# A change to a kernel

A Trainium2 kernel in Tile for eight cores. Each change is traced through the code before it is run; then its result is given, and at the end why.

## The inputs

From the reference program:

~~~python
D_MODEL = 1024
BATCH = 1
SEQ = 2048
DEPTH = 1
CHUNK = 64
HEAD_DIM = 64
FOX_HEADS = 8
SWA_HEADS = 8
SWA_KV_HEADS = 2
WINDOW = 128
WINDOW_CHUNKS = WINDOW // CHUNK
Q_BLOCK = 128
FOX_WIDTH = FOX_HEADS * HEAD_DIM
SWA_WIDTH = SWA_HEADS * HEAD_DIM
SWA_KV_WIDTH = SWA_KV_HEADS * HEAD_DIM
SPLIT_SIZES = (FOX_WIDTH, FOX_WIDTH, FOX_WIDTH, FOX_HEADS, FOX_WIDTH,
               SWA_WIDTH, SWA_KV_WIDTH, SWA_KV_WIDTH, SWA_WIDTH,
               D_MODEL, D_MODEL)
D_IN = sum(SPLIT_SIZES)
EPS = 1e-6
NEG_INF = -1e30
kernel_name = "hybrid_fox_swa_gated_block"
_drawn_inputs = setup_float32
def setup_float32(seed: int = 0) -> dict:
    key = jax.random.key(0)
    ks = jax.random.split(key, 16)
    f32 = jnp.float32
    nrm = lambda k, shape, s: jax.random.normal(k, shape, f32) * s
    return {
        "x": nrm(ks[0], (BATCH, SEQ, D_MODEL), 1.0),
        "c": nrm(ks[1], (BATCH, D_MODEL), 1.0),
        "w_ada": nrm(ks[2], (DEPTH, D_MODEL, 3 * D_MODEL), 0.5 * D_MODEL ** -0.5),
        "b_ada": nrm(ks[3], (DEPTH, 3 * D_MODEL), 0.01),
        "norm_g": 1.0 + nrm(ks[4], (DEPTH, D_MODEL), 0.02),
        "w_in": nrm(ks[5], (DEPTH, D_MODEL, D_IN), D_MODEL ** -0.5),
        "b_forget": jax.random.uniform(ks[6], (DEPTH, FOX_HEADS), f32, 1.0, 4.0),
        "fox_q_g": 1.0 + nrm(ks[7], (DEPTH, HEAD_DIM), 0.02),
        "fox_k_g": 1.0 + nrm(ks[8], (DEPTH, HEAD_DIM), 0.02),
        "w_o_fox": nrm(ks[9], (DEPTH, FOX_WIDTH, D_MODEL), FOX_WIDTH ** -0.5),
        "swa_q_g": 1.0 + nrm(ks[10], (DEPTH, HEAD_DIM), 0.02),
        "swa_k_g": 1.0 + nrm(ks[11], (DEPTH, HEAD_DIM), 0.02),
        "swa_sinks": nrm(ks[12], (DEPTH, SWA_HEADS), 0.5),
        "w_o_swa": nrm(ks[13], (DEPTH, SWA_WIDTH, D_MODEL), SWA_WIDTH ** -0.5),
        "w_out": nrm(ks[14], (DEPTH, D_MODEL, D_MODEL), D_MODEL ** -0.5),
    }
def setup_float32(seed=0):
    import zlib
    import numpy as np
    out = dict(_drawn_inputs(seed))
    spreads = {}
    factors = {'b_ada': 8.0,
     'norm_g': 8.0,
     'fox_q_g': 8.0,
     'fox_k_g': 8.0,
     'swa_q_g': 8.0,
     'swa_k_g': 8.0,
     'swa_sinks': 8.0}
    for name, (base, spread) in spreads.items():
        noise = np.random.default_rng([zlib.crc32(name.encode()), seed]).standard_normal(out[name].shape)
        drawn = base * np.exp(spread * noise) if base else spread * noise
        out[name] = __import__('jax').numpy.asarray(drawn.astype(out[name].dtype))
    for name, factor in factors.items():
        out[name] = (out[name] * factor).astype(out[name].dtype)
    return out
def setup_inputs():
    return {k: jnp.asarray(v).astype(jnp.bfloat16) for k, v in setup_float32(0).items()}
~~~

## The kernel

This version passes the check below.

~~~python
import numpy as np
from contextlib import ExitStack
import concourse.bass as bass
from concourse import mybir
from concourse.expressions import smax
from concourse.libnrt import (
    PhysicalAddress,
    get_dma_mask_from_physical,
    logical_to_physical_core_id,
)
F32 = mybir.dt.float32
F16 = mybir.dt.float16
BF16 = mybir.dt.bfloat16
AF = mybir.ActivationFunctionType
ALU = mybir.AluOpType
AX = mybir.AxisListType
EPS = 1e-6
NEG = -1e30
ALL = [list(range(8))]
def input_shard_spec():
    ranks = ("core_a", "core_b", "hbm")
    return {"c": (None, ranks), "w_ada": (None, ranks, None)}
def bc(ap, dim, n):
    shp = list(ap.shape)
    shp[dim] = n
    return ap.broadcast_to(shp)
def run_all(gen):
    for _ in gen:
        pass
def merge(*gens):
    st = [[g, n, 0] for g, n in gens]
    tot = max(n for _, n in gens)
    for i in range(tot):
        for s in st:
            while s[0] is not None and s[2] * tot < (i + 1) * s[1]:
                s[2] += 1
                if next(s[0], "end") == "end":
                    s[0] = None
        yield
    for s in st:
        if s[0] is not None:
            for _ in s[0]:
                yield
def kernel(tc, ins, outs):
    nc = tc.nc
    x, c, w_ada, b_ada, norm_g = ins["x"], ins["c"], ins["w_ada"], ins["b_ada"], ins["norm_g"]
    w_in, b_forget = ins["w_in"], ins["b_forget"]
    w_o_fox, w_o_swa, w_out = ins["w_o_fox"], ins["w_o_swa"], ins["w_out"]
    out = outs[0]
    mm = nc.tensor.matmul
    act = nc.scalar.activation
    V = nc.vector
    G = nc.gpsimd
    pq = np.arange(128)
    alibi = np.zeros((128, 4, 128), np.float32)
    for j in range(4):
        head = 2 * j + pq // 64
        slope = 2.0 ** (-(head + 1.0))
        dist = np.abs(64 + (pq % 64)[:, None] - np.arange(128)[None, :])
        alibi[:, j, :] = -slope[:, None] * dist
    alibi_c = nc.inline_tensor(alibi.reshape(128, 512), name="c_alibi")
    hflag = np.zeros((8, 64), np.float32)
    hflag[0, :] = NEG
    hflag_c = nc.inline_tensor(hflag, name="c_hflag")
    sel = np.zeros((8, 16, 2), np.float32)
    for r in range(8):
        for s in range(2):
            sel[r, s * 8 + r, s] = 1.0
    sel_c = nc.inline_tensor(sel.reshape(128, 2), name="c_sel")
    pid = nc.partition_id()
    es = ExitStack()
    with es:
        E = es.enter_context
        cp = E(tc.sbuf_pool(name="cp", bufs=1))
        ps_mm = E(tc.psum_pool(name="ps_mm", bufs=2))
        ps_t = E(tc.psum_pool(name="ps_t", bufs=1))
        ps_a = E(tc.psum_pool(name="ps_a", bufs=2))
        ps_b = E(tc.psum_pool(name="ps_b", bufs=2))
        ps_y = E(tc.psum_pool(name="ps_y", bufs=1))
        arena = E(tc.sbuf_pool(name="arena", bufs=1))
        def bankA():
            return ps_a.tile([128, 512], F32, name="bA")
        def bankB():
            return ps_b.tile([128, 512], F32, name="bB")
        def bankM():
            return ps_mm.tile([128, 512], F32, name="mm")
        def bankT():
            return ps_t.tile([128, 1024], F16, name="pt")
        ada_rcv = cp.tile([24, 8, 128], F16, name="ada_rcv")
        lf_rcv = cp.tile([16, 8, 256], F16, name="lf_rcv")
        rcvf = cp.tile([128, 8, 6, 128], F16, name="rcvf")
        ya_rcv = [cp.tile([64, 8, 128], F16, name=f"ya_rcv{s}") for s in range(2)]
        cc1 = tc.collective(
            replica_groups=ALL, shared_outs=[ada_rcv[:], lf_rcv[:], rcvf[0:64]], sems=3)
        cc = cc1.__enter__()
        ep_es = ExitStack()
        ep = ep_es.enter_context(tc.sbuf_pool(name="ep", bufs=1))
        sqp = ep_es.enter_context(tc.sbuf_pool(name="sqp", bufs=2))
        stg = ep.tile([64, 8, 6, 128], F16, name="stg")
        ccol = ep.tile([128, 1], BF16, name="ccol")
        wada = ep.tile([128, 3072], BF16, name="wada")
        xo = cp.tile([128, 2, 1024], BF16, name="xo")
        xh = ep.tile([128, 1024], BF16, name="xh")
        sm = ep.tile([32, 128], BF16, name="sm")
        sm2 = ep.tile([97, 64], BF16, name="sm2")
        bfb = cp.tile([128, 8], BF16, name="bfb")
        w_f = cp.tile([128, 8, 8], BF16, name="w_f")
        wfx = arena.tile([128, 8, 4, 512], BF16, name="wfx", offset=0)
        w_swa = arena.tile([128, 8, 768], BF16, name="w_swa", offset=32768)
        w_zb = arena.tile([128, 8, 512], BF16, name="w_zb", offset=45056)
        w_ga = cp.tile([128, 8, 1024], BF16, name="w_ga")
        w_gb = cp.tile([128, 8, 1024], BF16, name="w_gb")
        xr = x[0]
        wiv = w_in[0].rearrange("(k p) n -> p k n", p=128)
        SP = nc.sync
        AQ = nc.scalar
        ms = es.enter_context(ExitStack())
        ET = mybir.EngineType
        ms.enter_context(tc.manual_schedule(engines={ET.SP, ET.PE, ET.DVE, ET.Activation}))
        AQ.dma_start(out=ccol[:], in_=c[0:1, :].rearrange("o p -> p o"))
        AQ.dma_start(out=wada[:], in_=w_ada[0])
        nc.scalar.preload_act_table_set("natural_log_exp_and_others")
        AQ.dma_start(out=sm[0:24, :], in_=b_ada[0].rearrange("(r p) -> r p", p=128))
        AQ.dma_start(out=sm[24:32, :], in_=norm_g[0].rearrange("(r p) -> r p", p=128))
        SP.dma_start(out=xo[:], in_=xr.rearrange("(s t) d -> t s d", s=2)[bass.ds(pid * 128, 128)])
        SP.dma_start(out=wfx[:, :, 1, 0:256], in_=wiv[:, :, 0:256])
        SP.dma_start(out=w_f[:], in_=wiv[:, :, 1536:1544])
        V.memset(sm2[:], 0.0)
        epsb = cp.tile([128, 1], F32, name="epsb")
        V.memset(epsb[:], EPS)
        id32 = cp.tile([128, 128], F32, name="id32")
        G.memset(id32[:], 1.0)
        G.affine_select(out=id32[:], in_=id32[:], pattern=[[1, 128]], compare_op=ALU.is_equal, fill=0.0, base=0, channel_multiplier=-1)
        id16 = cp.tile([128, 128], F16, name="id16")
        V.tensor_copy(id16[:], id32[:])
        idb = cp.tile([128, 128], BF16, name="idb")
        V.tensor_copy(idb[:], id32[:])
        ones_t = cp.tile([128, 128], F32, name="ones_t")
        tri_t = cp.tile([128, 128], F32, name="tri_t")
        cm_t = cp.tile([128, 128], F32, name="cm_t")
        nmk = cp.tile([128, 128], BF16, name="nmk")
        G.memset(ones_t[:], 1.0)
        G.affine_select(out=tri_t[:], in_=ones_t[:], pattern=[[1, 128]], compare_op=ALU.is_ge, fill=0.0, base=0, channel_multiplier=-1)
        G.memset(nmk[:], 0.0)
        G.affine_select(out=nmk[:], in_=nmk[:], pattern=[[1, 128]], compare_op=ALU.is_ge, fill=NEG, base=0, channel_multiplier=-1)
        G.memset(cm_t[:], 0.0)
        G.affine_select(out=cm_t[:], in_=cm_t[:], pattern=[[-1, 128]], compare_op=ALU.is_ge, fill=NEG, base=0, channel_multiplier=1)
        G.dma_start(out=bfb[:], in_=bc(b_forget[0:1, :], 0, 128))
        for i, nm in enumerate(["fox_q_g", "fox_k_g", "swa_q_g", "swa_k_g"]):
            G.dma_start(out=sm2[32 * i:32 * i + 1, :], in_=ins[nm][:, :])
        qv = rcvf[:].rearrange("d r (w s) t -> d w s r t", s=2)
        zer = cp.tile([128, 16], F32, name="zer")
        V.memset(zer[:], 0.0)
        vf = cp.tile([128, 16, 66], F16, name="vf")
        V.memset(vf[:, :, 64:66], 2.0)
        zz = cp.tile([128, 128], F16, name="zz")
        V.memset(zz[:], 0.0)
        mxs = cp.tile([128, 16, 5], F32, name="mxs")
        V.memset(mxs[:], -3.0e38)
        sce = ep.tile([128, 2], F32, name="sce")
        sc = ep.tile([128, 1], F16, name="sc")
        V.tensor_scalar_max(sce[:, 0:1], ccol[:], -80.0)
        act(sce[:, 1:2], sce[:, 0:1], AF.Exp, scale=-1.0)
        V.tensor_scalar_add(sce[:, 1:2], sce[:, 1:2], 1.0)
        V.reciprocal(sce[:, 1:2], sce[:, 1:2])
        V.tensor_mul(sc[:], sce[:, 1:2], ccol[:])
        pc = bankM()
        for j in range(24):
            mm(pc[:, j:j + 1], lhsT=wada[:, j * 128:(j + 1) * 128], rhs=sc[:], start=True, stop=True)
        acol = ep.tile([128, 24], F32, name="acol")
        V.tensor_copy(acol[:], pc[:, 0:24])
        pr_ = bankM()
        nc.tensor.transpose(pr_[0:24, 0:128], acol[:], id32[:])
        arow = ep.tile([24, 128], F16, name="arow")
        V.tensor_copy(arow[:], pr_[0:24, 0:128])
        i0 = cc.remote_dma_broadcast_einops(ada_rcv[:], arow[:], remote_sem=cc.sems[0], repeat="R p f -> S p R f")
        cc.wait_inc(cc.sems[0], i0, acquire=[ada_rcv[:]])
        for s in range(2):
            G.memset(qv[64:128, 0, s], 0.0)
            G.memset(qv[64:128, 1, s], 0.0)
            G.memset(qv[64:67, 0, s], 1.0)
            G.memset(qv[64:65, 0, s], 1024.0)
            G.memset(qv[96:98, 1, s], -1.0)
            G.memset(qv[96:97, 1, s], -1024.0)
        V.tensor_copy(wfx[0:1, 0, 1, 256:257], arow[0:1, 0:1])
        SP.dma_start(out=wfx[:, :, 1, 256:512], in_=wiv[:, :, 256:512])
        SP.dma_start(out=wfx[:, :, 2, :], in_=wiv[:, :, 512:1024])
        V.tensor_copy(xh[0:1, 0:1], arow[0:1, 0:1])
        V.tensor_copy(xh[64:65, 0:1], arow[0:1, 0:1])
        SP.dma_start(out=xh[0:64, :], in_=xr[bass.ds(smax(pid * 128 - 64, 0), 64), :])
        SP.dma_start(out=xh[64:128, :], in_=xr[bass.ds(pid * 128 + 960, 64), :])
        SP.dma_start(out=wfx[:, :, 0, :], in_=wiv[:, :, 1024:1536])
        SP.dma_start(out=w_swa[:], in_=wiv[:, :, 2056:2824])
        self_ = cp.tile([16, 2], F32, name="self_")
        selt = cp.tile([16, 2], F16, name="selt")
        SP.dma_start(out=self_[:], in_=sel_c[bass.ds(pid * 16, 16), :])
        sinkb = cp.tile([128, 4], BF16, name="sinkb")
        skv = ins["swa_sinks"].rearrange("o (j t) -> o t j", t=2)
        for hf in range(2):
            SP.dma_start(out=sinkb[hf * 64:(hf + 1) * 64, :], in_=bc(skv[0:1, hf, :], 0, 64))
        hm = cp.tile([128, 64], F32, name="hm")
        SP.dma_start(out=hm[:], in_=bc(hflag_c[bass.ds(pid, 1), :], 0, 128))
        alibi_t = cp.tile([128, 4, 128], F32, name="alibi_t")
        SP.dma_start(out=alibi_t[:], in_=alibi_c[:, :].rearrange("p (j k) -> p j k", j=4))
        SP.dma_start(out=wfx[:, :, 3, :], in_=wiv[:, :, 1544:2056])
        ssq = cp.tile([128, 3], F32, name="ssq")
        rst = cp.tile([128, 3], F32, name="rst")
        xn = ep.tile([128, 3, 1024], F16, name="xn")
        xT = ep.tile([128, 2, 8, 128], F16, name="xT")
        xTf = xT[:].rearrange("p s k t -> p (s k t)")
        act(xTf[:, 0:1024], xo[:, 0, :], AF.Square, accum_out=ssq[:, 0:1])
        V.tensor_tensor_reduce(out=xTf[:, 1024:2048], in0=xo[:, 1, :], in1=xo[:, 1, :], scale=1.0, scalar=0.0,
                               op0=ALU.mult, op1=ALU.add, accum_out=ssq[:, 1:2])
        pxs = []
        for s in range(2):
            act(rst[:, s:s + 1], ssq[:, s:s + 1], AF.Ln, scale=1.0 / 1024, bias=epsb[:])
            act(rst[:, s:s + 1], rst[:, s:s + 1], AF.Exp, scale=-0.5)
            V.tensor_scalar_mul(xn[:, s, :], xo[:, s, :], rst[:, s:s + 1])
            pxs.append((bankA, bankB)[s]()[:].bitcast(F16))
            for k in range(8):
                nc.tensor.transpose(pxs[s][:, k * 128:(k + 1) * 128], xn[:, s, k * 128:(k + 1) * 128], id16[:])
        smT = cp.tile([128, 32], F32, name="smT")
        pt = bankT()[:].bitcast(BF16)
        nc.tensor.transpose(pt[:, 0:32], sm[:, :], idb[0:32, 0:32])
        V.tensor_copy(smT[:], pt[:, 0:32])
        pb = bankM()
        for r in range(8):
            mm(pb[:, 0:24], lhsT=ada_rcv[:, r, :], rhs=id16[0:24, 0:24], start=(r == 0), stop=(r == 7))
        ada = cp.tile([128, 24], F32, name="ada")
        V.tensor_add(ada[:], pb[:, 0:24], smT[:, 0:24])
        am = cp.tile([128, 8], F32, name="am")
        V.scalar_tensor_tensor(out=am[:], in0=ada[:, 8:16], scalar=1.0, in1=smT[:, 24:32], op0=ALU.add, op1=ALU.mult)
        hT = cp.tile([128, 8, 384], F16, name="hT")
        for k in range(8):
            V.tensor_scalar(hT[:, k, 0:128], pxs[0][:, k * 128:(k + 1) * 128], am[:, k:k + 1], ada[:, k:k + 1], op0=ALU.mult, op1=ALU.add)
            act(hT[:, k, 128:256], pxs[1][:, k * 128:(k + 1) * 128], AF.Identity, scale=am[:, k:k + 1], bias=ada[:, k:k + 1])
        pt = bankT()[:].bitcast(BF16)
        nc.tensor.transpose(pt[0:64, 0:97], sm2[:, :], idb[0:97, 0:97])
        gT = cp.tile([64, 4], F32, name="gT")
        V.tensor_copy(gT[:], pt[0:64, 0:128].rearrange("p (i o) -> p i o", o=32)[:, :, 0])
        gfx = cp.tile([64, 1], F32, name="gfx")
        V.scalar_tensor_tensor(out=gfx[:], in0=gT[:, 0:1], scalar=0.125, in1=gT[:, 1:2], op0=ALU.mult, op1=ALU.mult)
        gsw = cp.tile([64, 1], F32, name="gsw")
        V.scalar_tensor_tensor(out=gsw[:], in0=gT[:, 2:3], scalar=0.125, in1=gT[:, 3:4], op0=ALU.mult, op1=ALU.mult)
        g16 = cp.tile([128, 8], F16, name="g16")
        V.tensor_scalar_mul(g16[:], ada[:, 16:24], 0.5)
        ms.close()
        ms.enter_context(tc.manual_schedule(engines={ET.SP}))
        qkn = ep.tile([128, 4, 512], F16, name="qkn")
        def tok_proj(bank, s, wv, parts=1):
            pq_ = bank()
            n = 512 // parts
            for q in range(parts):
                for k in range(8):
                    mm(pq_[:, q * n:(q + 1) * n], lhsT=hT[:, k, s * 128:(s + 1) * 128], rhs=wv(k)[:, q * n:(q + 1) * n], start=(k == 0), stop=(k == 7))
            return pq_
        def tok_sq(pq_):
            sq = sqp.tile([128, 512], F32, name="sq")
            act(sq[:], pq_[:], AF.Square)
            ss = ep.tile([128, 2, 8], F32, name="ss", bufs=2)
            V.tensor_reduce(ss[:, 0, :], sq[:].rearrange("p (g d) -> p g d", d=64), AX.X, ALU.add)
            act(ss[:, 1, :], ss[:, 0, :], AF.Ln, scale=1.0 / 64, bias=epsb[:])
            act(ss[:, 1, :], ss[:, 1, :], AF.Exp, scale=-0.5)
            return ss
        def tok_norm(dst, pq_, ss):
            V.tensor_mul(dst.rearrange("p (h d) -> p h d", d=64), pq_[:].rearrange("p (h d) -> p h d", d=64),
                         bc(ss[:, 1, :].unsqueeze(2), 2, 64))
        def qk_trans(s, w):
            pt = bankT()
            for j in range(4):
                nc.tensor.transpose(pt[:, j * 128:(j + 1) * 128], qkn[:, 2 * s + w, j * 128:(j + 1) * 128], id16[:])
            hv = stg[:].rearrange("d (j e) w t -> d j e w t", e=2)
            for e in range(2):
                o = hv[:, :, e, 2 * w + s, :]
                i = pt[e * 64:(e + 1) * 64, 0:512].rearrange("p (j t) -> p j t", j=4)
                if e == 1:
                    act(o, i, AF.Copy, scale=(gfx[:] if w == 1 else 1.0))
                elif w == 1:
                    V.tensor_scalar_mul(o, i, gfx[:])
                else:
                    V.tensor_copy(o, i)
        def v_bank(f2):
            pv = bankM()
            for f in range(2):
                for k in range(8):
                    mm(pv[:, f * 256:(f + 1) * 256], lhsT=wfx[:, k, 0, (2 * f2 + f) * 128:(2 * f2 + f + 1) * 128], rhs=hT[:, k, 0:256],
                       start=(k == 0), stop=(k == 7))
            pvv = pv[:].rearrange("p (f s t) -> p f s t", f=2, s=2)
            hv = stg[:].rearrange("d (f e) w t -> d f e w t", e=2)
            nc.scalar.copy(hv[:, 2 * f2:2 * f2 + 2, 0, 4:6, :], pvv[0:64])
            V.tensor_copy(hv[:, 2 * f2:2 * f2 + 2, 1, 4:6, :], pvv[64:128])
        wq = lambda k: wfx[:, k, 1, :]
        wk = lambda k: wfx[:, k, 2, :]
        pq0 = tok_proj(bankA, 0, wq, 2)
        pq1 = tok_proj(bankB, 1, wq, 1)
        ssq0 = tok_sq(pq0)
        pf = bankM()
        for s in range(2):
            for k in range(8):
                mm(pf[:, s * 8:(s + 1) * 8], lhsT=hT[:, k, s * 128:(s + 1) * 128], rhs=w_f[:, k, :], start=(k == 0), stop=(k == 7))
        tok_norm(qkn[:, 0, :], pq0, ssq0)
        fm = ep.tile([128, 2, 8], F32, name="fm")
        lf = ep.tile([128, 2, 8], F32, name="lf")
        V.tensor_add(fm[:], pf[:, 0:16].rearrange("p (s h) -> p s h", s=2), bc(bfb[:].unsqueeze(1), 1, 2))
        act(lf[:], fm[:], AF.Abs)
        act(lf[:], lf[:], AF.Exp, scale=-1.0)
        act(lf[:], lf[:], AF.Ln, bias=1.0)
        V.scalar_tensor_tensor(out=lf[:], in0=fm[:], scalar=0.0, in1=lf[:], op0=ALU.min, op1=ALU.subtract)
        pk0 = tok_proj(bankA, 0, wk)
        ssq1 = tok_sq(pq1)
        tok_norm(qkn[:, 2, :], pq1, ssq1)
        plt = bankM()
        nc.tensor.transpose(plt[0:16, 0:128], lf[:].rearrange("p s h -> p (s h)"), id32[:])
        lrow = ep.tile([16, 256], F16, name="lrow")
        V.tensor_copy(lrow[:, 0:128], plt[0:16, 0:128])
        V.tensor_sub(lrow[:, 128:256], plt[0:16, 0:128], lrow[:, 0:128])
        il = cc.remote_dma_broadcast_einops(lf_rcv[:], lrow[:], remote_sem=cc.sems[1], repeat="R p f -> S p R f")
        ssk0 = tok_sq(pk0)
        qk_trans(0, 0)
        tok_norm(qkn[:, 1, :], pk0, ssk0)
        pk1 = tok_proj(bankB, 1, wk)
        ssk1 = tok_sq(pk1)
        qk_trans(1, 0)
        tok_norm(qkn[:, 3, :], pk1, ssk1)
        act(xn[:, 2, :], xh[:], AF.Square, accum_out=ssq[:, 2:3])
        act(rst[:, 2:3], ssq[:, 2:3], AF.Ln, scale=1.0 / 1024, bias=epsb[:])
        act(rst[:, 2:3], rst[:, 2:3], AF.Exp, scale=-0.5)
        V.tensor_scalar_mul(xn[:, 2, :], xh[:], rst[:, 2:3])
        v_bank(0)
        qk_trans(0, 1)
        ph = bankA()[:].bitcast(F16)
        for k in range(8):
            nc.tensor.transpose(ph[:, k * 128:(k + 1) * 128], xn[:, 2, k * 128:(k + 1) * 128], id16[:])
        v_bank(1)
        qk_trans(1, 1)
        i1 = cc.remote_dma_broadcast_einops(
            rcvf[0:64].rearrange("d r w t -> d r (w t)"), stg[:].rearrange("d r w t -> d r (w t)"),
            remote_sem=cc.sems[2], rearrange="R d S x -> S d R x")
        cc.wait_inc(cc.sems[1], il, acquire=[lf_rcv[:]])
        cc.wait_inc(cc.sems[2], i1, acquire=[rcvf[0:64]])
        V.tensor_copy(w_zb[0:1, 0, 0:1], stg[0:1, 7, 3, 127:128])
        SP.dma_start(out=w_zb[:], in_=wiv[:, :, 2824:3336])
        SP.dma_start(out=w_ga[:], in_=wiv[:, :, 3336:4360])
        SP.dma_start(out=w_gb[:], in_=wiv[:, :, 4360:5384])
        QTs = cp.tile([64, 4, 8, 64], F16, name="QTs")
        KTs = cp.tile([64, 2, 2, 192], F16, name="KTs")
        vw = cp.tile([128, 4, 128], F16, name="vw")
        qsn = cp.tile([128, 2, 512], F16, name="qsn")
        ksn = cp.tile([128, 3, 128], F16, name="ksn")
        ws = lambda k: w_swa[:, k, 0:512]
        pqs = [tok_proj(bankB, 0, ws), tok_proj(bankA, 1, ws)]
        for k in range(8):
            V.tensor_scalar(hT[:, k, 256:384], ph[:, k * 128:(k + 1) * 128], am[:, k:k + 1], ada[:, k:k + 1], op0=ALU.mult, op1=ALU.add)
            if k == 3:
                sss = [tok_sq(pqs[0])]
        sss.append(tok_sq(pqs[1]))
        for s in range(2):
            tok_norm(qsn[:, s, :], pqs[s], sss[s])
        V.tensor_copy(selt[:], self_[:])
        pF = bankB()
        for r in range(8):
            for hl in range(2):
                mm(pF[:, 64:80].rearrange("p (s r) -> p r s", s=2)[:, r, :], lhsT=lf_rcv[:, r, hl * 128:(hl + 1) * 128], rhs=selt[:],
                   start=(hl == 0), stop=(hl == 1))
        lfh = cp.tile([128, 16], F32, name="lfh")
        V.tensor_copy(lfh[:], pF[:, 64:80])
        pk1, pk2 = bankB(), bankA()
        pks = [pk1[:, 0:256], pk1[:, 256:512], pk2[:, 0:256]]
        for i in range(3):
            for k in range(8):
                mm(pks[i], lhsT=hT[:, k, i * 128:(i + 1) * 128], rhs=w_swa[:, k, 512:768], start=(k == 0), stop=(k == 7))
        sqk = ep.tile([128, 3, 128], F32, name="sqk")
        ssk = ep.tile([128, 2, 6], F32, name="ssk")
        act(sqk[:, 0:2, :], pk1[:].rearrange("p (i n) -> p i n", i=2)[:, :, 0:128], AF.Square)
        act(sqk[:, 2, :], pk2[:, 0:128], AF.Square)
        V.tensor_reduce(ssk[:, 0, :], sqk[:].rearrange("p i (g d) -> p (i g) d", d=64), AX.X, ALU.add)
        act(ssk[:, 1, :], ssk[:, 0, :], AF.Ln, scale=1.0 / 64, bias=epsb[:])
        act(ssk[:, 1, :], ssk[:, 1, :], AF.Exp, scale=-0.5)
        for i in range(3):
            V.tensor_mul(ksn[:, i, :].rearrange("p (g d) -> p g d", d=64), pks[i][:, 0:128].rearrange("p (g d) -> p g d", d=64),
                         bc(ssk[:, 1, 2 * i:2 * i + 2].unsqueeze(2), 2, 64))
        for s in range(2):
            nc.scalar.mul(vw[0:64, 2 * s, :], pk2[s * 64:(s + 1) * 64, 128:256], 0.5)
            nc.scalar.mul(vw[64:128, 2 * s, :], pks[s][0:64, 128:256], 0.5)
            nc.scalar.mul(vw[:, 2 * s + 1, :], pks[s][:, 128:256], 0.5)
        def k_trans():
            pt = bankT()
            for i in range(3):
                nc.tensor.transpose(pt[:, i * 128:(i + 1) * 128], ksn[:, i, :], id16[:])
            for g in range(2):
                V.tensor_scalar_mul(KTs[:, g, :, 64:192], pt[g * 64:(g + 1) * 64, 0:256].rearrange("p (s t) -> p s t", s=2), gsw[:])
                V.tensor_scalar_mul(KTs[:, g, :, 0:64], pt[g * 64:(g + 1) * 64, 256:384].rearrange("p (s t) -> p s t", s=2), gsw[:])
        def q_trans(s):
            pt = bankT()
            for j in range(4):
                nc.tensor.transpose(pt[:, j * 128:(j + 1) * 128], qsn[:, s, j * 128:(j + 1) * 128], id16[:])
            for hf in range(2):
                o = QTs[:, 2 * s:2 * s + 2, :, :].rearrange("p c (j t) q -> p t j c q", t=2)[:, hf]
                i = pt[hf * 64:(hf + 1) * 64, 0:512].rearrange("p (j c q) -> p j c q", j=4, c=2)
                (V.tensor_copy if hf == 0 else nc.scalar.copy)(o, i)
        sz = [cp.tile([128, 4, 256], F16, name=f"sz{i}") for i in range(2)]
        def z_units(which, pool, nm):
            for f2 in range(2):
                pz = bankM()
                for f in range(2):
                    ff = 2 * f2 + f
                    for k in range(8):
                        w = wfx[:, k, 3, ff * 128:(ff + 1) * 128] if which == 0 else w_zb[:, k, ff * 128:(ff + 1) * 128]
                        mm(pz[:, f * 256:(f + 1) * 256], lhsT=w, rhs=hT[:, k, 0:256], start=(k == 0), stop=(k == 7))
                    if f == 1:
                        zt = pool.tile([128, 512], F32, name=nm)
                        act(zt[:], pz[:], AF.Tanh, scale=0.5)
                        V.scalar_tensor_tensor(out=sz[which][:, 2 * f2:2 * f2 + 2, :].rearrange("p f t -> p (f t)"), in0=zt[:], scalar=1.0, in1=pz[:],
                                               op0=ALU.add, op1=ALU.mult)
                    yield
        mm(pF[:, 0:16], lhsT=tri_t[:], rhs=lfh[:], start=True, stop=True)
        mm(pF[:, 16:32], lhsT=ones_t[:], rhs=lfh[:], start=True, stop=True)
        tot = cp.tile([128, 16], F32, name="tot")
        inc = cp.tile([128, 16], F32, name="inc")
        V.tensor_copy(tot[:], pF[:, 16:32])
        V.tensor_tensor_scan(inc[:], tot[:], zer[:], 0.0, ALU.add, ALU.add)
        V.tensor_sub(inc[:], inc[:], tot[:])
        nF = cp.tile([128, 16], F32, name="nF")
        fs = cp.tile([128, 16, 3], F16, name="fs")
        V.scalar_tensor_tensor(out=nF[:], in0=pF[:, 0:16], scalar=-1.0, in1=inc[:], op0=ALU.mult, op1=ALU.subtract)
        V.tensor_scalar_mul(fs[:, :, 0], nF[:], 1.0 / 1024)
        V.scalar_tensor_tensor(out=nF[:], in0=fs[:, :, 0], scalar=-1024.0, in1=nF[:], op0=ALU.mult, op1=ALU.add)
        V.tensor_copy(fs[:, :, 1], nF[:])
        V.tensor_sub(nF[:], nF[:], fs[:, :, 1])
        V.tensor_copy(fs[:, :, 2], nF[:])
        z0 = z_units(0, sqp, "sq")
        next(z0)
        next(z0)
        k_trans()
        q_trans(0)
        for g in range(4):
            pg = (bankA, bankB)[g % 2]()
            for i in range(4):
                mm(pg[0:3, i * 128:(i + 1) * 128], lhsT=fs[:, 4 * g + i, :], rhs=id16[:], start=True, stop=True)
            nc.scalar.copy(qv[64:67, 1, g // 2, (g % 2) * 4:(g % 2) * 4 + 4, :], pg[0:3, :].rearrange("p (i t) -> p i t", i=4))
        next(z0)
        q_trans(1)
        run_all(z0)
        ep_es.close()
        ms.close()
        lp = E(tc.sbuf_pool(name="lp", bufs=1, reuse_waits="tile"))
        wp = E(tc.sbuf_pool(name="wp", bufs=2, reuse_waits="tile"))
        woa = lp.tile([128, 4, 1024], BF16, name="woa")
        wob = lp.tile([128, 4, 1024], BF16, name="wob")
        wo2 = lp.tile([128, 8, 1024], F16, name="wo2")
        wo = wo2[:].bitcast(BF16)
        SP.dma_start(out=wob[:], in_=w_o_swa[0].rearrange("(k p) n -> p k n", p=128))
        SP.dma_start(out=woa[:], in_=w_o_fox[0].rearrange("(k p) n -> p k n", p=128))
        SP.dma_start(out=wo, in_=w_out[0].rearrange("(k p) n -> p k n", p=128))
        def Qb(i, rows):
            return qv[0:rows, 0, i // 8, i % 8, :]
        def Kb(j, rows):
            return qv[0:rows, 1, j // 8, j % 8, :]
        cc1.__exit__(None, None, None)
        pieces = [(1, 0, 512), (1, 512, 512), (0, 0, 256), (0, 256, 256), (0, 512, 256), (0, 768, 256)]
        rcv = [arena.tile([128, 8, w], BF16, name=f"rcv{i}", offset=st * 16384 + c0 * 16) for i, (st, c0, w) in enumerate(pieces)]
        cc = E(tc.collective(replica_groups=ALL, shared_outs=[y[:] for y in ya_rcv] + [r[:] for r in rcv], sems=8))
        tg = arena.tile([128, 8, 2, 256], F16, name="tg", offset=32768)
        ybT = cp.tile([128, 4, 256], F16, name="ybT")
        mg = cp.tile([128, 2, 8, 128], F16, name="mg")
        ob = arena.tile([128, 2, 1024], BF16, name="ob", offset=40960)
        tS = arena.tile([128, 2, 4, 128], F32, name="tS", offset=45056)
        pr = arena.tile([128, 8, 128], F32, name="spr", offset=49152)
        def gate_units():
            for f in range(8):
                pg = bankM()
                for s, w in enumerate([w_ga, w_gb]):
                    for k in range(8):
                        mm(pg[:, s * 256:(s + 1) * 256], lhsT=w[:, k, f * 128:(f + 1) * 128], rhs=hT[:, k, 0:256], start=(k == 0), stop=(k == 7))
                    if s == 1:
                        act(tg[:, f, :, :], pg[:].rearrange("p (s t) -> p s t", s=2), AF.Tanh, scale=0.5)
                    yield
        def o_units(s, which):
            w, yy = (woa, None) if which == 0 else (wob, ybT)
            for f4 in range(2):
                po = bankM()
                for f in range(4):
                    ff = 4 * f4 + f
                    for k in range(4):
                        rhs = ybT[:, k, s * 128:(s + 1) * 128] if which == 1 else yaT[s][:, k, :]
                        mm(po[:, f * 128:(f + 1) * 128], lhsT=w[:, k, ff * 128:(ff + 1) * 128], rhs=rhs, start=(k == 0), stop=(k == 3))
                    if f == 1:
                        yield
                dst = mg[:, s, 4 * f4:4 * f4 + 4, :]
                if which == 0:
                    mt = wp.tile([128, 4, 128], F16, name="mt")
                V.scalar_tensor_tensor(out=dst if which == 1 else mt[:], in0=tg[:, 4 * f4:4 * f4 + 4, which, s * 128:(s + 1) * 128], scalar=1.0,
                                       in1=po[:].rearrange("p (f t) -> p f t", f=4), op0=ALU.add, op1=ALU.mult)
                if which == 0:
                    V.tensor_add(dst, dst, mt[:])
                yield
        sinks = bc(sinkb[:].unsqueeze(1), 1, 2)
        bias0 = lp.tile([128, 4, 128], F32, name="bias0")
        G.tensor_copy(bias0[:], alibi_t[:])
        G.tensor_add(bias0[:, :, 0:64], bias0[:, :, 0:64], bc(hm[:].unsqueeze(1), 1, 4))
        def swa_units():
            for s in range(2):
                for cidx in range(2):
                    ch = 2 * s + cidx
                    pS = bankM()
                    for j in range(4):
                        mm(pS[:, j * 128:(j + 1) * 128], lhsT=QTs[:, ch, 2 * j:2 * j + 2, :].rearrange("p h q -> p (h q)"),
                           rhs=KTs[:, j // 2, s, cidx * 64:cidx * 64 + 128], start=True, stop=True)
                    V.tensor_add(tS[:, cidx], pS[:].rearrange("p (j k) -> p j k", j=4), bias0[:] if ch == 0 else alibi_t[:])
                yield
                smn = wp.tile([128, 4, 8], F32, name="smn")
                mx, nmx, es_, l = (smn[:, i, :] for i in range(4))
                V.tensor_reduce(mx.rearrange("p (c j) -> p c j", c=2), tS[:], AX.X, ALU.max)
                V.tensor_max(mx.rearrange("p (c j) -> p c j", c=2), mx.rearrange("p (c j) -> p c j", c=2), sinks)
                V.tensor_scalar_mul(nmx, mx, -1.0)
                V.tensor_add(es_.rearrange("p (c j) -> p c j", c=2), nmx.rearrange("p (c j) -> p c j", c=2), sinks)
                act(es_, es_, AF.Exp)
                for j in range(8):
                    act(pr[:, j, :], tS[:, j // 4, j % 4, :], AF.Exp, bias=nmx[:, j:j + 1], accum_out=l[:, j:j + 1])
                yield
                V.tensor_add(l, l, es_)
                V.reciprocal(l, l)
                P = wp.tile([128, 8, 128], F16, name="sP", bufs=1)
                V.tensor_mul(P[:], pr[:], bc(l.unsqueeze(2), 2, 128))
                yield
                pt = bankM()[:].bitcast(F16)
                for j in range(8):
                    nc.tensor.transpose(pt[:, j * 128:(j + 1) * 128], P[:, j, :], id16[:])
                PT = wp.tile([128, 2, 512], F16, name="sPT", bufs=1)
                nc.scalar.copy(PT[:].rearrange("p c n -> p (c n)"), pt)
                yield
                for cidx in range(2):
                    ch = 2 * s + cidx
                    pY = bankM()
                    for g in range(2):
                        mm(pY[0:64, g * 256:(g + 1) * 256], lhsT=vw[:, ch, g * 64:(g + 1) * 64], rhs=PT[:, cidx, g * 256:(g + 1) * 256],
                           start=True, stop=True)
                    yv = pY[0:64, :].rearrange("p (j t q) -> p t j q", j=4, t=2)
                    for hf in range(2):
                        V.tensor_mul(ybT[hf * 64:(hf + 1) * 64, :, ch * 64:(ch + 1) * 64], yv[:, hf],
                                     sz[1][hf * 64:(hf + 1) * 64, :, ch * 64:(ch + 1) * 64])
                yield
        gb = lp.tile([128, 1024], F16, name="gb")
        def wout_prep():
            for i in range(2):
                pgt = bankM()
                for r in range(4):
                    mm(pgt[:, r * 128:(r + 1) * 128], lhsT=bc(g16[:, 4 * i + r:4 * i + r + 1], 1, 128), rhs=id16[:], start=True, stop=True)
                nc.scalar.copy(gb[:, i * 512:(i + 1) * 512], pgt[:])
            for k in range(8):
                G.tensor_mul(wo2[:, k, :], wo[:, k, :], gb[:])
                yield
        def fillers():
            gu = gate_units()
            for _ in range(6):
                next(gu)
                yield
            yield from z_units(1, wp, "zt")
            yield from merge((swa_units(), 10), (gu, 10), (wout_prep(), 9))
            for s in (1, 0):
                yield from o_units(s, 1)
        fl = fillers()
        def fill(n=1):
            for _ in range(n):
                next(fl, None)
        pt = bankT()
        for j in range(16):
            nc.tensor.transpose(pt[:, j * 64:(j + 1) * 64], rcvf[0:64, j % 8, 4 + j // 8, :], id16[0:64, 0:64])
        nc.scalar.copy(vf[:, :, 0:64], pt[:].rearrange("p (j d) -> p j d", j=16))
        mag = cp.tile([128, 4, 2], F16, name="mag")
        mrow = cp.tile([128, 16], F32, name="mrow")
        yT = cp.tile([64, 2048], F16, name="yT")
        def pass1(g):
            for i in range(4 * g, 4 * g + 4):
                for ck in range(g + 1):
                    w = 512 if ck < g else (i % 4) * 128 + 128
                    p1 = bankA()
                    mm(p1[:, 0:w], lhsT=Qb(i, 128), rhs=qv[0:128, 1, ck // 2, (ck % 2) * 4:(ck % 2) * 4 + w // 128, :], start=True, stop=True)
                    if ck < g:
                        V.tensor_reduce(mxs[:, i, ck:ck + 1], p1[:, 0:512], AX.X, ALU.max)
                    else:
                        if w > 128:
                            V.tensor_reduce(mxs[:, i, ck:ck + 1], p1[:, 0:w - 128], AX.X, ALU.max)
                        dj = wp.tile([128, 128], F32, name="dj")
                        V.tensor_tensor_reduce(out=dj[:], in0=p1[:, w - 128:w], in1=cm_t[:], scale=1.0, scalar=-3.0e38,
                                               op0=ALU.add, op1=ALU.max, accum_out=mxs[:, i, 4:5])
                    yield
        def mrows(g):
            sl = slice(4 * g, 4 * g + 4)
            V.tensor_reduce(mrow[:, sl], mxs[:, sl, :], AX.X, ALU.max)
            V.tensor_scalar_mul(mag[:, :, 0], mrow[:, sl], 1.0 / 1024)
            V.scalar_tensor_tensor(out=mag[:, :, 1], in0=mag[:, :, 0], scalar=-1024.0, in1=mrow[:, sl], op0=ALU.mult, op1=ALU.add)
            pm = bankA()
            for i in range(4):
                mm(pm[0:2, i * 128:(i + 1) * 128], lhsT=mag[:, i, :], rhs=id16[:], start=True, stop=True)
            V.tensor_copy(qv[96:98, 0, g // 2, (g % 2) * 4:(g % 2) * 4 + 4, :], pm[0:2, :].rearrange("p (i t) -> p i t", i=4))
        py_of = {}
        def pass2(g):
            py = py_of[g] = ps_y.tile([128, 4, 66], F32, name="py")
            mm(py[:, 0, 0:8], lhsT=zz[:], rhs=zz[:, 0:8], start=True, stop=False, skip_group_check=True)
            nk = 4 * g + 4
            def pv(j, PT):
                r = max(0, j - 4 * g)
                for i in range(r, 4):
                    mm(py[:, i, :], lhsT=PT[:, (i - r) * 128:(i - r + 1) * 128], rhs=vf[:, j, :], start=False, stop=(j == 4 * g + i),
                       skip_group_check=True)
            pend = []
            for j in range(nk):
                r = max(0, j - 4 * g)
                w = 512 - r * 128
                p2 = bankB()
                dg = j >= 4 * g
                if dg:
                    mm(p2[:, 0:128], lhsT=idb[:], rhs=nmk[:], start=True, stop=False, skip_group_check=True)
                b0 = (g % 2) * 4 + r
                mm(p2[:, 0:w], lhsT=Kb(j, 128), rhs=qv[0:128, 0, g // 2, b0:b0 + 4 - r, :], start=not dg, stop=True, skip_group_check=dg)
                PT = wp.tile([128, 512], F16, name="PT", bufs=4)
                act(PT[:, 0:w], p2[:, 0:w], AF.Exp)
                pend.append((j, PT))
                if len(pend) > 2:
                    pv(*pend.pop(0))
                yield
            for p in pend:
                pv(*p)
                yield
        def yout(g):
            rl = wp.tile([128, 4], F32, name="rl")
            y16 = wp.tile([128, 4, 64], F16, name="y16")
            V.reciprocal(rl[:], py_of[g][:, :, 64])
            V.tensor_mul(y16[:], py_of[g][:, :, 0:64], bc(rl[:].unsqueeze(2), 2, 64))
            pt = bankT()
            for i in range(4):
                nc.tensor.transpose(pt[0:64, i * 128:(i + 1) * 128], y16[:, i, :], id16[:])
            V.tensor_copy(yT[:, g * 512:(g + 1) * 512], pt[0:64, 0:512])
        yaT = {}
        def a2a(s):
            i2 = cc.remote_dma_broadcast_einops(ya_rcv[s][:], yT[:, s * 1024:(s + 1) * 1024], remote_sem=cc.sems[s],
                                                rearrange="R d (S t) -> S d R t")
            cc.wait_inc(cc.sems[s], i2, acquire=[ya_rcv[s][:]])
        def ya_cols(s):
            yaT[s] = cp.tile([128, 4, 128], F16, name=f"yaT{s}")
            yrv = ya_rcv[s][:].rearrange("d (j t) q -> d t j q", t=2)
            for hf in range(2):
                V.tensor_mul(yaT[s][hf * 64:(hf + 1) * 64], yrv[:, hf], sz[0][hf * 64:(hf + 1) * 64, :, s * 128:(s + 1) * 128])
        def step(gen, every):
            for n, _ in enumerate(gen):
                if n % every == every - 1:
                    fill(1)
        def max_stream():
            for g in (3, 2, 1, 0):
                yield from pass1(g)
                mrows(g)
                yield
        def att_stream():
            for g in (3, 2, 1, 0):
                yield from pass2(g)
                yout(g)
                if g == 2:
                    a2a(1)
                yield
        def urgent(gen):
            while True:
                with tc.high_priority(offset=80):
                    if next(gen, "end") == "end":
                        return
                yield
        ms_ = urgent(max_stream())
        for n in range(17):
            next(ms_, None)
            if n % 2 == 1:
                fill(1)
        step(merge((urgent(att_stream()), 52), (ms_, 34)), 2)
        a2a(0)
        run_all(fl)
        ov = out[0].rearrange("(s r p) d -> s p r d", s=2, p=128)
        for s in (1, 0):
            ya_cols(s)
            run_all(o_units(s, 0))
            for i, (st, c0, w) in enumerate(pieces):
                if st != s:
                    continue
                pw = (bankA, bankB)[i % 2]()
                for k in range(8):
                    mm(pw[:, 0:w], lhsT=mg[:, s, k, :], rhs=wo2[:, k, c0:c0 + w], start=(k == 0), stop=(k == 7))
                    if s == 1 and k == 6:
                        mm(pw[:, 0:w], lhsT=idb[:], rhs=xo[:, s, c0:c0 + w], start=False, stop=False)
                if s == 1:
                    nc.scalar.copy(ob[:, s, c0:c0 + w], pw[:, 0:w])
                else:
                    V.tensor_add(ob[:, s, c0:c0 + w], pw[:, 0:w], xo[:, s, c0:c0 + w])
                AQ.dma_start(out=ov[s, :, 0, c0:c0 + w], in_=ob[:, s, c0:c0 + w])
            for arm in tc.SwitchCoreId([mybir.EngineType.Pool, mybir.EngineType.SP], n=128):
                rank = arm.logical % 8
                base = arm.logical - rank
                phys = [logical_to_physical_core_id(base + q, arm.node_id_4, trn_type="TRN2") for q in range(8)]
                if rank == 0:
                    total = sum(bin(get_dma_mask_from_physical(phys[q], phys[0])).count("1") for q in range(1, 8))
                    for i, (st, c0, w) in enumerate(pieces):
                        if st == s:
                            cc.wait_inc(cc.sems[2 + i], total, acquire=[rcv[i][:]])
                            SP.dma_start(out=ov[s, :, 1:8, c0:c0 + w], in_=rcv[i][:, 1:8, :])
                else:
                    pa = PhysicalAddress.from_phys(phys[0], node_id=arm.node_id_4)
                    mask = get_dma_mask_from_physical(phys[rank], phys[0])
                    for i, (st, c0, w) in enumerate(pieces):
                        if st == s:
                            cc.remote_dma(rcv[i][:, rank, :], ob[:, s, c0:c0 + w], remote_sem=cc.sems[2 + i],
                                          pid=pa.pnc, routing_id=pa.rid, dma_engine_mask=mask)
~~~

## The check

Each version is built for the chip and then run in the instruction-level simulator with its race detector on. The run must end, and the outputs must be finite and agree with the reference within bounds. A version can fail by a data race, a semaphore race, a deadlock, NaN or inf, wrong values, a read of memory that it has not written, or a refusal by the build. The simulator fills memory that was never written with NaN and refuses most reads of bytes that still belong to an earlier tile. Tile gives a tile its slot at its first write; tiles of one tag take their slots in the order in which the code first writes them, while other ready work may be reordered; a deadlock over slots is found when the kernel is built. The race detector takes semaphore waits and drains, with what follows from them, as order. Queue order serves between TensorE's matmuls and transposes, except in the row-tile case below; on another engine it does not order a compute instruction's write after an earlier compute instruction's read, whatever the distance. It also counts as data races, when nothing orders them, two engines on one PSUM bank and 32-partition quadrant, reads included; two matmuls from different row tiles of one tiling mode into one bank and quadrant; and two Pool instructions in which different Q7 cores both read or both write the same 16 partitions, the cores being counted from each operand's start partition. A wait on an engine's compute instruction covers its earlier compute instructions. Most reads of SBUF or PSUM bytes last written under another tensor's name are refused, padding included.

## Change 1, to the kernel above

~~~diff
--- before.py
+++ after.py
@@ -178,6 +178,7 @@
         for s in range(2):
             G.memset(qv[64:128, 0, s], 0.0)
             G.memset(qv[64:128, 1, s], 0.0)
+            G.memset(qv[64:128, 2, s], 0.0)
             G.memset(qv[64:67, 0, s], 1.0)
             G.memset(qv[64:65, 0, s], 1024.0)
             G.memset(qv[96:98, 1, s], -1.0)
@@ -342,11 +343,13 @@
         SP.dma_start(out=w_zb[:], in_=wiv[:, :, 2824:3336])
         SP.dma_start(out=w_ga[:], in_=wiv[:, :, 3336:4360])
         SP.dma_start(out=w_gb[:], in_=wiv[:, :, 4360:5384])
-        QTs = cp.tile([64, 4, 8, 64], F16, name="QTs")
-        KTs = cp.tile([64, 2, 2, 192], F16, name="KTs")
+        QTs = cp.tile([128, 4, 8, 64], F16, name="QTs")
+        KTs = cp.tile([128, 2, 2, 192], F16, name="KTs")
+        G.memset(QTs[64:128], 0.0)
+        G.memset(KTs[64:128], 0.0)
         vw = cp.tile([128, 4, 128], F16, name="vw")
-        qsn = cp.tile([128, 2, 512], F16, name="qsn")
-        ksn = cp.tile([128, 3, 128], F16, name="ksn")
+        qsn = ep.tile([128, 2, 512], F16, name="qsn")
+        ksn = ep.tile([128, 3, 128], F16, name="ksn")
         ws = lambda k: w_swa[:, k, 0:512]
         pqs = [tok_proj(bankB, 0, ws), tok_proj(bankA, 1, ws)]
         for k in range(8):
@@ -388,14 +391,14 @@
             for i in range(3):
                 nc.tensor.transpose(pt[:, i * 128:(i + 1) * 128], ksn[:, i, :], id16[:])
             for g in range(2):
-                V.tensor_scalar_mul(KTs[:, g, :, 64:192], pt[g * 64:(g + 1) * 64, 0:256].rearrange("p (s t) -> p s t", s=2), gsw[:])
-                V.tensor_scalar_mul(KTs[:, g, :, 0:64], pt[g * 64:(g + 1) * 64, 256:384].rearrange("p (s t) -> p s t", s=2), gsw[:])
+                V.tensor_scalar_mul(KTs[0:64, g, :, 64:192], pt[g * 64:(g + 1) * 64, 0:256].rearrange("p (s t) -> p s t", s=2), gsw[:])
+                V.tensor_scalar_mul(KTs[0:64, g, :, 0:64], pt[g * 64:(g + 1) * 64, 256:384].rearrange("p (s t) -> p s t", s=2), gsw[:])
         def q_trans(s):
             pt = bankT()
             for j in range(4):
                 nc.tensor.transpose(pt[:, j * 128:(j + 1) * 128], qsn[:, s, j * 128:(j + 1) * 128], id16[:])
             for hf in range(2):
-                o = QTs[:, 2 * s:2 * s + 2, :, :].rearrange("p c (j t) q -> p t j c q", t=2)[:, hf]
+                o = QTs[0:64, 2 * s:2 * s + 2, :, :].rearrange("p c (j t) q -> p t j c q", t=2)[:, hf]
                 i = pt[hf * 64:(hf + 1) * 64, 0:512].rearrange("p (j c q) -> p j c q", j=4, c=2)
                 (V.tensor_copy if hf == 0 else nc.scalar.copy)(o, i)
         sz = [cp.tile([128, 4, 256], F16, name=f"sz{i}") for i in range(2)]
@@ -421,7 +424,9 @@
         V.tensor_tensor_scan(inc[:], tot[:], zer[:], 0.0, ALU.add, ALU.add)
         V.tensor_sub(inc[:], inc[:], tot[:])
         nF = cp.tile([128, 16], F32, name="nF")
-        fs = cp.tile([128, 16, 3], F16, name="fs")
+        fsw = cp.tile([128, 176], F16, name="fsw")
+        G.memset(fsw[:], 0.0)
+        fs = fsw[:, 0:48].rearrange("p (j c) -> p j c", c=3)
         V.scalar_tensor_tensor(out=nF[:], in0=pF[:, 0:16], scalar=-1.0, in1=inc[:], op0=ALU.mult, op1=ALU.subtract)
         V.tensor_scalar_mul(fs[:, :, 0], nF[:], 1.0 / 1024)
         V.scalar_tensor_tensor(out=nF[:], in0=fs[:, :, 0], scalar=-1024.0, in1=nF[:], op0=ALU.mult, op1=ALU.add)
@@ -436,7 +441,7 @@
         for g in range(4):
             pg = (bankA, bankB)[g % 2]()
             for i in range(4):
-                mm(pg[0:3, i * 128:(i + 1) * 128], lhsT=fs[:, 4 * g + i, :], rhs=id16[:], start=True, stop=True)
+                mm(pg[:, i * 128:(i + 1) * 128], lhsT=fsw[:, 12 * g + 3 * i:12 * g + 3 * i + 128], rhs=id16[:], start=True, stop=True)
             nc.scalar.copy(qv[64:67, 1, g // 2, (g % 2) * 4:(g % 2) * 4 + 4, :], pg[0:3, :].rearrange("p (i t) -> p i t", i=4))
         next(z0)
         q_trans(1)
@@ -533,11 +538,11 @@
                     ch = 2 * s + cidx
                     pY = bankM()
                     for g in range(2):
-                        mm(pY[0:64, g * 256:(g + 1) * 256], lhsT=vw[:, ch, g * 64:(g + 1) * 64], rhs=PT[:, cidx, g * 256:(g + 1) * 256],
+                        mm(pY[:, g * 256:(g + 1) * 256], lhsT=bc(vw[:, ch, g * 64:(g + 1) * 64].unsqueeze(1), 1, 2), rhs=PT[:, cidx, g * 256:(g + 1) * 256],
                            start=True, stop=True)
-                    yv = pY[0:64, :].rearrange("p (j t q) -> p t j q", j=4, t=2)
+                    yv = pY[:].rearrange("p (j t q) -> p t j q", j=4, t=2)
                     for hf in range(2):
-                        V.tensor_mul(ybT[hf * 64:(hf + 1) * 64, :, ch * 64:(ch + 1) * 64], yv[:, hf],
+                        V.tensor_mul(ybT[hf * 64:(hf + 1) * 64, :, ch * 64:(ch + 1) * 64], yv[hf * 64:(hf + 1) * 64, hf],
                                      sz[1][hf * 64:(hf + 1) * 64, :, ch * 64:(ch + 1) * 64])
                 yield
         gb = lp.tile([128, 1024], F16, name="gb")
@@ -563,11 +568,14 @@
         def fill(n=1):
             for _ in range(n):
                 next(fl, None)
-        pt = bankT()
-        for j in range(16):
-            nc.tensor.transpose(pt[:, j * 64:(j + 1) * 64], rcvf[0:64, j % 8, 4 + j // 8, :], id16[0:64, 0:64])
-        nc.scalar.copy(vf[:, :, 0:64], pt[:].rearrange("p (j d) -> p j d", j=16))
-        mag = cp.tile([128, 4, 2], F16, name="mag")
+        for hf, bank in enumerate((bankA, bankB)):
+            pt = bank()
+            for j in range(8):
+                mm(pt[:, j * 64:(j + 1) * 64], lhsT=rcvf[:, j, 4 + hf, :], rhs=id16[:, 0:64], start=True, stop=True)
+            (nc.scalar.copy if hf else V.tensor_copy)(vf[:, 8 * hf:8 * hf + 8, 0:64], pt[:].rearrange("p (j d) -> p j d", j=8))
+        magw = cp.tile([128, 136], F16, name="magw")
+        G.memset(magw[:], 0.0)
+        mag = magw[:, 0:8].rearrange("p (i c) -> p i c", c=2)
         mrow = cp.tile([128, 16], F32, name="mrow")
         yT = cp.tile([64, 2048], F16, name="yT")
         def pass1(g):
@@ -592,7 +600,7 @@
             V.scalar_tensor_tensor(out=mag[:, :, 1], in0=mag[:, :, 0], scalar=-1024.0, in1=mrow[:, sl], op0=ALU.mult, op1=ALU.add)
             pm = bankA()
             for i in range(4):
-                mm(pm[0:2, i * 128:(i + 1) * 128], lhsT=mag[:, i, :], rhs=id16[:], start=True, stop=True)
+                mm(pm[:, i * 128:(i + 1) * 128], lhsT=magw[:, 2 * i:2 * i + 128], rhs=id16[:], start=True, stop=True)
             V.tensor_copy(qv[96:98, 0, g // 2, (g % 2) * 4:(g % 2) * 4 + 4, :], pm[0:2, :].rearrange("p (i t) -> p i t", i=4))
         py_of = {}
         def pass2(g):
@@ -629,9 +637,12 @@
             V.reciprocal(rl[:], py_of[g][:, :, 64])
             V.tensor_mul(y16[:], py_of[g][:, :, 0:64], bc(rl[:].unsqueeze(2), 2, 64))
             pt = bankT()
-            for i in range(4):
-                nc.tensor.transpose(pt[0:64, i * 128:(i + 1) * 128], y16[:, i, :], id16[:])
-            V.tensor_copy(yT[:, g * 512:(g + 1) * 512], pt[0:64, 0:512])
+            for i in range(2):
+                nc.tensor.transpose(pt[:, i * 128:(i + 1) * 128], y16[:, 2 * i:2 * i + 2, :].rearrange("p i d -> p (i d)"), id16[:])
+            yv = yT[:, g * 512:(g + 1) * 512].rearrange("d (a e t) -> d a e t", a=2, e=2)
+            pv_ = pt[:, 0:256].rearrange("p (a t) -> p a t", a=2)
+            V.tensor_copy(yv[:, :, 0, :], pv_[0:64])
+            nc.scalar.copy(yv[:, :, 1, :], pv_[64:128])
         yaT = {}
         def a2a(s):
             i2 = cc.remote_dma_broadcast_einops(ya_rcv[s][:], yT[:, s * 1024:(s + 1) * 1024], remote_sem=cc.sems[s],
~~~

### Trace

**Step 1. Hunks.**
a. A Pool memset of `qv[64:128, 2, s]`, which is `rcvf[64:128, :, 4+s, :]`.
b. `QTs` and `KTs` grow from 64 to 128 partitions, with Pool memsets of the upper halves; `qsn` and `ksn` move from `cp` to `ep`.
c. `k_trans` and `q_trans` write `[0:64]` of those tiles.
d. `fs` becomes a view of `fsw` [128,176], zeroed by Pool.
e. The `pg` matmul uses 128 stationary columns of `fsw` and fills all partitions of its bank.
f. `pY` is filled on 128 partitions from a broadcast `vw`; half `hf` is read from partitions `hf*64` up.
g. `vf` is built by matmuls in one bankA and one bankB tile instead of sixteen transposes in bankT.
h. `mag` becomes a view of `magw` [128,136]; `pm` fills 128 partitions.
i. `yout` makes two 128x128 transposes, evacuated by VectorE and ScalarE.

**Step 2. Hunk a with g.** Are rows 64 to 127 of the V part written before PE reads them? `qv` has the order d, w, s, r, t, so `qv[64:128, 2, s]` is [64, 8, 128] over w index 4+s. For s=0 and 1 that covers all of `rcvf[64:128, 0:8, 4:6, :]`. PE reads `rcvf[:, j, 4 + hf, :]`: first j=0, w=4; a middle trip j=7, w=4; last j=7, w=5. Rows 0 to 63 arrive remotely and are acquired by `cc.wait_inc(cc.sems[2], i1, acquire=[rcvf[0:64]])`, and rows 64 to 127 are zero. The memset is a tracked write to the same tile.

Do Pool cores collide?

**Step 3. Values of g.** The product is `rcvf[:, j, 4+hf, :].T @ id16[:, 0:64]`, shape [128,64]. Identity rows 64 to 127 are zero in columns 0 to 63, so each output is V transposed, exactly. Eight 64-column blocks fill 512 fp32 columns, which is one 2 KiB bank. The Trainium skill's PSUM page says that `first_mm` clears bits over the whole bank but leaves data; nothing accumulates here, so repeated `start=True` is harmless. Block j of half hf goes to `vf[:, 8*hf+j]`, which matches the former index 8*(j//8)+j%8. The two copies write disjoint parts of `vf`, and columns 64 and 65 keep 2.0.

Can the slots lock? bankA and bankB have two slots each. Their earlier users, the `pg` tiles, are drained by `nc.scalar.copy`, and the new tiles are drained at once by VectorE and ScalarE, before `pass1` or `pass2` need anything. There is no cycle.

**Step 4. Hunks b and c.** With K=128 the score matmul takes `QTs[:, ch, 2*j:2*j+2, :]` and `KTs[:, j//2, s, ...]`. Upper rows are zero on both sides, and both were written by `G.memset(QTs[64:128], 0.0)` and its twin under the same name. Lower rows: `KTs[0:64, g, :, 64:192]` and `[..., 0:64]` cover all 192 columns; `q_trans(0)` and `(1)` cover the four chunks. The sum is unchanged.

Do `qsn` and `ksn` outlive `ep`? The last reads are `q_trans(1)` and `k_trans()`, both before `ep_es.close()`. The tiles of `lp` may reuse those bytes, and `woa`, `wob` and `wo2` wait through the tile releases.

Could the Pool memsets lie behind a wait that depends on them? The sends `il` and `i1` depend on `lrow` and `stg`, neither of which needs `QTs`, so no cycle is formed.

**Step 5. Space.** Late total per partition before the change: cp about 100184, arena 53248, lp 36864, wp about 16672, in all about 206968 bytes against about 212,800 usable. The change takes 2048+768 from cp and adds 256 (`fsw`) and 256 (`magw`), so about 204664 remain. In the early phase cp, arena, ep (about 37916 before the move) and sqp (4096) sum near 195 KB, and moving 2816 bytes between two open pools adds nothing. It fits.

**Step 6. Hunks d and e.** The stationary slice starts at 12g+3i: 0 for g=0, i=0; 18 for g=1, i=2; 45 for g=3, i=3, ending at 173 within 176. Output rows 0 to 2 are columns `fs[:, 4g+i, 0:3]`. The other rows hold later entries or zeros, all finite, and are not read. Could the zeroing land after the `fs` writes? Both are writes to tile `fsw`, the memset is traced first, and Tile orders the overlap. A start of 3 elements is 6 bytes, a multiple of the 2-byte element, so it is aligned.

**Step 7. Hunk h.** The slice 2i to 2i+128 ends at 134 for i=3, within 136. Rows 0 and 1 are `mag[:, i, 0:2]`. Per group g=3,2,1,0, VectorE rewrites columns 0 to 7 after PE has read them; the overlap is a tracked write after read across engines. Four 128-column outputs fill the bank, and only `pm[0:2, :]` is read. `magw` is zeroed once, and the remaining columns stay zero.

**Step 8. Hunk f.** `bc(vw[...].unsqueeze(1), 1, 2)` is [128,2,64] with a zero step: 128 stationary columns. Is it legal? A stationary operand is a start plus step/count pairs, and partitions come from dim 0 alone. `wout_prep` already uses a zero-step stationary operand in two dims; a three-dim one is not printed elsewhere, and the Trainium skill's SBUF page describes operands as four-dim step/count patterns, so the chip has room for it. Whether the builder accepts the extra dim is not shown in the printed lines.

Output row 64*e+d repeats row d. `yv[hf*64:(hf+1)*64, hf]` is [64, 4, 64], matching `ybT` and `sz[1]` at the same start. Only one input is in PSUM. Head order (j t q) is unchanged: g=0 holds heads 0 to 3.

**Step 9. Hunk i.** `y16[:, 2i:2i+2, :]` flattens to 128 contiguous columns. After the transpose, `pt[e*64+d, a*128+t]` is block 2a+e. The view `(a e t)` of 512 columns puts it at block 2a+e of `yT`, as before. Both evacuations are [64,2,128]; the second reads partitions 64 to 127 and writes 0 to 63, both legal quadrant starts. The transposed pairs are unit-step fp16 and even in count.

Do VectorE and ScalarE conflict in the bank? They read partitions 0-63 and 64-127, which are different quadrants, and Tile orders same-bank accesses besides. `a2a(1)` follows `yout(3)` and `yout(2)`; its read of `yT[:, 1024:2048]` depends on both writers, as the send of `stg` did. `py_of[g]` is untouched.

**Step 10. Weighing.** No value, order or space fault was found. The riskiest new access is the full-height read `rcvf[:, j, 4 + hf, :]`, closed by `G.memset(qv[64:128, 2, s], 0.0)`. A residual doubt is the three-dim broadcast stationary operand, which a builder check might refuse. The forecast is a pass.

Verdict before the run: it passes the check (chance of passing: 83 in 100).

### Result

The version was refused by the build.

~~~text
AssertionError: matmul: the stationary operand (lhsT) lowers to [[512, 128], [0, 2], [1, 64]], which must be a [K, M] pattern with exactly one free dimension (got 3 dims including the partition dim); slice or rearrange lhsT so its free dims merge (the compiler back end: "RHS AP can only have one free dimension")
~~~

## Trying a fix

Step 8 left open whether the builder takes the three-dim broadcast stationary operand; it does not. In `[[512, 128], [0, 2], [1, 64]]`, 512 is `vw`'s row, 0 by 2 is the `unsqueeze` broadcast, and 64 is one group's columns. A repair needs 128 columns in one free dim.

~~~diff
--- before.py
+++ after.py
@@ -538,11 +538,10 @@
                     ch = 2 * s + cidx
                     pY = bankM()
+                    mm(pY[:], lhsT=vw[:, ch, :], rhs=PT[:, cidx, :], start=True, stop=True)
                     for g in range(2):
-                        mm(pY[:, g * 256:(g + 1) * 256], lhsT=bc(vw[:, ch, g * 64:(g + 1) * 64].unsqueeze(1), 1, 2), rhs=PT[:, cidx, g * 256:(g + 1) * 256],
-                           start=True, stop=True)
-                    yv = pY[:].rearrange("p (j t q) -> p t j q", j=4, t=2)
-                    for hf in range(2):
-                        V.tensor_mul(ybT[hf * 64:(hf + 1) * 64, :, ch * 64:(ch + 1) * 64], yv[hf * 64:(hf + 1) * 64, hf],
-                                     sz[1][hf * 64:(hf + 1) * 64, :, ch * 64:(ch + 1) * 64])
+                        yv = pY[g * 64:(g + 1) * 64, g * 256:(g + 1) * 256].rearrange("p (j t q) -> p t j q", j=2, t=2)
+                        for hf in range(2):
+                            V.tensor_mul(ybT[hf * 64:(hf + 1) * 64, 2 * g:2 * g + 2, ch * 64:(ch + 1) * 64], yv[:, hf],
+                                         sz[1][hf * 64:(hf + 1) * 64, 2 * g:2 * g + 2, ch * 64:(ch + 1) * 64])
                 yield
         gb = lp.tile([128, 1024], F16, name="gb")
~~~

`vw[:, ch, :]` is 128 contiguous columns, so the operand has one free dim. Output row 64*g+d at columns 256*g up holds group g's heads; the other blocks are finite and unread. Four multiplies cover all of `ybT`, each with one PSUM input. No space is added. What remains is a fault that the build refusal hid, above all the new partial-height Pool memsets, whose neighbours count their cores from other starts; like neighbours stand in the passing kernel. Chance of passing: 77 in 100.

The patched version passed the check.

The run confirms that `vw[:, ch, :]` builds and that the outputs agree in the simulator; it was not run on a chip. "A repair needs 128 columns in one free dim" holds only for a repair that keeps the 128 stationary columns: the 64-column slice of the passing kernel also has one free dim and builds. The patch cures the fault and keeps 128 stationary columns. It gives up reading half `hf` from partitions `hf*64` up, and uses four shorter multiplies per chunk instead of two. "Four multiplies cover all of `ybT`" is false: they cover the 64 columns of one `ch`. No hunk was tested alone.

## Why change 1 failed

The rule comes from the message: a matmul's stationary operand must be a [K, M] pattern with exactly one free dimension after merging. Two free dims that each count more than one element merge only if the outer step equals the inner step times the inner count, and a zero step over a longer run does not. Before the change the operand was `vw[:, ch, g * 64:(g + 1) * 64]`, a plain slice with a single contiguous free dim.

On a chip. The build refuses this version, so no program exists and nothing reaches a chip.

The trace in hindsight. Step 8 reached the place and said that the printed lines do not show whether the builder accepts the extra dim, but it did not pursue the doubt. It asked whether the zero-step operand is legal and leaned on four-dim step/count patterns, a general statement about operands that does not settle what the builder accepts for `lhsT`. It also cited `wout_prep`, rightly as two dims with the partition; `bc(g16[:, 4 * i + r:4 * i + r + 1], 1, 128)` has one free dim, so it is no precedent for two.

In the printed code every other `lhsT` has, or merges to, one free dim: even `QTs[:, ch, 2 * j:2 * j + 2, :].rearrange("p h q -> p (h q)")` is rearranged, while moving operands such as `qv[0:128, 1, ck // 2, ...]` may keep two. That pattern was a warning, and step 10 did treat it as a residual doubt, but ranked it below the `rcvf` read.

Step 5's changes in space agree with the printed shapes, padding aside; the patched version adds no space and was built.

To carry over. When a change puts a broadcast or unsqueezed view into a matmul's `lhsT`, write out its step/count pairs and check that the free dims merge into one; a zero outer step over a longer run does not merge.
